# A change to a kernel

A Trainium2 kernel in raw Bass. Each change is traced through the code before it is run; then its result is given, and at the end why.

## The inputs

From the reference program:

~~~python
D_MODEL = 1024
BATCH = 1
SEQ = 256
DEPTH = 2
CTX_LEN = 256
GRID_W = 64
N_HEADS = 16
HEAD_DIM = D_MODEL // N_HEADS
D_FF = 2816
N_MIXERS = 2
NA_KH_MAX = 8
NA_KW = 16
NA_QC = 16
NA_KBW = 2 * NA_KW
CONV_W = 3
ROPE_BASE = 10000.0
N_MOD = 9
N_NA_LAYERS = (DEPTH + N_MIXERS - 1) // N_MIXERS
N_CONV_LAYERS = DEPTH // N_MIXERS
DN_ALPHA = (2.0 * DEPTH) ** 0.25
DN_BETA = (8.0 * DEPTH) ** -0.25
LN_EPS = 1e-6
N_META = 16
CHUNK = 128
PAD = CHUNK
ROPE_THETA = 10000.0
EPS = 1e-6
LB_FLOOR = 1e-30
RET_HEADS = 4
RET_DK = 128
RET_DV = 256
HG_HEADS = 8
HG_DK = 128
HG_DV = 128
DA_HEADS = 8
DA_DH = 64
DA_DV = 2 * DA_DH
N_BRANCH = 3
BRANCH_WIDTH = 1024
Q_BLOCK = 128
MASK_VALUE = -1e30
RET_QK_W = RET_HEADS * RET_DK
RET_V_W = RET_HEADS * RET_DV
HG_K_W = HG_HEADS * HG_DK
HG_V_W = HG_HEADS * HG_DV
DA_QK_W = DA_HEADS * 2 * DA_DH
DA_V_W = DA_HEADS * DA_DV
IN_WIDTH = sum(IN_SPLITS)
F32 = jnp.float32
_drawn_inputs = setup_inputs
def setup_inputs(seed=0):
    out = dict(first_inputs(seed))
    for name, value in second_inputs(seed + 1).items():
        if name != "x":
            out[name + "_2"] = value
    return out
def setup_inputs(seed=0):
    import zlib
    import numpy as np
    out = dict(_drawn_inputs(seed))
    spreads = {}
    factors = {'na_rpb': 26.951,
     'hg_lb_2': 13.119,
     'da_subln_g_2': 4.827,
     'norm_ffn_g_2': 2.842,
     'ffn_conv_b_2': 5.51,
     'norm_final_g_2': 8.114}
    for name, (base, spread) in spreads.items():
        noise = np.random.default_rng([zlib.crc32(name.encode()), seed]).standard_normal(out[name].shape)
        drawn = base * np.exp(spread * noise) if base else spread * noise
        out[name] = jnp.asarray(drawn.astype(out[name].dtype))
    for name, factor in factors.items():
        out[name] = (out[name] * factor).astype(out[name].dtype)
    return out
~~~

## The kernel

This version passes the check below. Parts that the changes do not touch are left out, as marked.

~~~python
from contextlib import ExitStack
import math
import numpy as np
import concourse.bass as bass
from concourse import mybir
F32 = mybir.dt.float32
F32R = mybir.dt.float32r
I32 = mybir.dt.int32
ALU = mybir.AluOpType
ACT = mybir.ActivationFunctionType
AX = mybir.AxisListType
P = 128
# ... lines 13 to 16 left out
SEQ = 256
# ... lines 18 to 20 left out
T2 = N_META + SEQ
# ... lines 22 to 29 left out
FIRST_PLACE = (0, 2, 1, 3)
# ... lines 31 to 33 left out
GRID_W, GRID_H = 64, SEQ // 64
RH = 4
HH = 8
DH = 8
# ... lines 38 to 116 left out
def gemm_steps(w):
    steps = []
    def add(name, units, src, layer=0, t0=0, T=SEQ, kch=SHALLOW, unroll=False):
        steps.append(dict(name=name, units=units, src=src, layer=layer, t0=t0, T=T, kch=kch, unroll=unroll))
    def plain(ap, col0=0):
        v = ap.rearrange("(k p) n -> p k n", p=P)
        def src(u, k0, nk):
# ... lines 124 to 127 left out
    def paired(ap, first, second):
        v = ap.rearrange("(k p) n -> p k n", p=P)
        def src(u, k0, nk):
# ... lines 131 to 133 left out
    for layer in range(DEPTH):
        for r in range(3):
            T = T1 if (layer, r) == (0, 0) else SEQ
            if r != 1:
                half = 0 if r == 0 else 1
# ... lines 139 to 155 left out
    for layer in range(DEPTH):
# ... lines 157 to 183 left out
    U, S = 0, 0
# ... lines 185 to 196 left out
RPB_W = 128
def two_block_kernel(nc, w, tokens, meta, cols_d, const1_d, const2_d, rpb_d, rpb_skew, out_d):
    steps, n_chunks = gemm_steps(w)
    ctx = ExitStack()
    with ctx:
# ... lines 202 to 214 left out
        R = Region(base)
# ... lines 216 to 223 left out
        ones = R.take("ones", [P, P])
# ... lines 225 to 231 left out
        A = Region(common_end)
# ... lines 233 to 261 left out
        NQ = A4.take("NQ", [P, KT, SEQ])
# ... lines 263 to 273 left out
        UP = A5.take("UP", [P, KT, SEQ + 2])
        CV = A5.take("CV", [P, KT, SEQ])
        A5.at = max(A5.at, e1_end)
        con2 = Region(arena // 32 * 32 - 4 * NC2 - 32).take("con2", [P, NC2])
        B = Region(common_end)
# ... lines 279 to 290 left out
        EX = B.take("EX", [P, KT, T2])
        MI = B.take("MI", [P, 24, T2])
        MJ = B.take("MJ", [P, 8, T2])
# ... lines 294 to 309 left out
        PS = ctx.enter_context(nc.psum_tensor("PS", [P, 8, PW], F32))
# ... lines 311 to 323 left out
        s_act = sem("act_epilogue")
# ... lines 325 to 354 left out
        for s in steps:
            s["act0"], s["mid0"], s["hid0"], s["gb0"], s["part0"] = act, mid, hid, gb, parts
            s["wide"] = s["name"] in ("glu", "res") and s["T"] == SEQ
# ... lines 358 to 364 left out
        def gate_sums(p):
            return GU[:, 2 * p:2 * p + 2, SEQ:2 * SEQ]
# ... lines 367 to 376 left out
        def behind(eng, s, split, epilogue, second=None, between=None, after=None, ahead_of=None):
            def two(i, first=False):
                for p in range(2):
                    u = 2 * i + p
                    *early, (S_last, slot_last, nk_last, more) = ahead(s, i, p)
                    for S, slot, nk, wanted in early:
# ... lines 383 to 423 left out
        def sm(name, c=0):
            names = ("ag", "ag_", "gate", "gate_", "xg", "xb", "ab", "ab_", "lbm0", "lbm1", "olb0", "olb1",
                     "sub", "lam", "t0", "t1", "t2", "t3")
            at = names.index(name + "_" * c) * KT
            return small[:, at:at + KT]
        def smcol(name, n, c=0, w=1):
            names = ("ag", "ag_", "gate", "gate_", "xg", "xb", "ab", "ab_", "lbm0", "lbm1", "olb0", "olb1",
                     "sub", "lam", "t0", "t1", "t2", "t3")
            return small[:, bass.ds(names.index(name + "_" * c) * KT + n, w)]
        turns_done, pairs_done = [0], [0]
        SUM_BANK, VAR_BANK, COL_BANK, ROW_BANK = 4, 5, 5, 6
        def bank(p, j, n=1):
            return PS[:, 2 * p + j:2 * p + j + n, :]
        def ones_pair(b, src, T, v):
            for k in (2 * v, 2 * v + 1):
                last = nc.tensor.matmul(PS[:, b, 0:T], ones[:], src[:, k, 0:T], start=(k == 0), stop=(k == KT - 1))
            return last
        def keep_busy(pe, n, bank=2):
            for _ in range(n):
                nc.tensor.matmul(PS[:, bank, 0:2 * P].rearrange("p (a t) -> p a t", a=2), ones[:], bc(ident, 2),
# ... lines 444 to 446 left out
        def ones_sum(dst, src, n):
            for k in range(n):
                last = nc.tensor.matmul(dst, ones[:], src[:, k, :], start=(k == 0), stop=(k == n - 1))
# ... lines 450 to 458 left out
        def gate_room(s, n):
            if s["name"] == "gate" and s["tile"] == 16:
                return MI[:, bass.ds(16 + n, 2), :]
# ... lines 462 to 493 left out
        s_dx = sem("da_masked_and_max")
# ... lines 495 to 515 left out
        s_osq = sem("head_squared")
        s_filled = sem("first_gate_tile_multiplied")
        s_fill = sem("gate_logits_copied")
        s_oms = sem("head_square_sum")
        s_oln = sem("head_log")
# ... lines 521 to 545 left out
        def half_first(layer, n):
            return 6 * layer + 2 * n
# ... lines 548 to 553 left out
        def head_rdev(n, half):
            if n == 0:
                return MJ[:, 2 * half:2 * half + 2, :]
            return (MJ[:, 0:8, :] if n == 1 else MI[:, 16:24, :])[:, 4 * half:4 * half + 4, :]
        def pair_rdev(n, v):
            if n == 0:
                return bc(MJ[:, v, :], 2)
            return (MJ[:, 0:8, :] if n == 1 else MI[:, 16:24, :])[:, 2 * v:2 * v + 2, :]
        def tail_logs(act, layer, n, half):
            rs = head_rdev(n, half)
            bias, scale = epsc[:, 0:1], 1.0 / (256 if n == 0 else 128)
            if n < 2:
                act.wait_ge(s_oms, oms_first(layer, n) + 2 * half + 2)
                b, w_ = ((2, 0)[half], 2) if n == 0 else (4 * half, 4)
# ... lines 568 to 577 stand in the diff
            act.wait_ge(s_oln, half_first(layer, n) + (2 if n == 2 else half + 1))
            rs = head_rdev(n, half)
            nc.scalar.activation(rs, rs, ACT.Exp, scale=-0.5).then_inc(s_ord, 1)
        def tail_high(act, layer, n, v):
            act.wait_ge(s_ot, pair_first(layer, n) + v + 1)
            nc.scalar.copy(OH[:, 2 * v:2 * v + 2, :], EX[:, 2 * v:2 * v + 2, :]).then_inc(s_oth, 1)
        def tail_scale(dve, layer, n, v):
            dve.wait_ge(s_ord, half_first(layer, n) + v // 2 + 1)
            y = EX[:, 2 * v:2 * v + 2, :]
# ... lines 587 to 591 left out
        def tail_low(dve, layer, n, v):
            dve.wait_ge(s_oth, pair_first(layer, n) + v + 1)
            t = slice(2 * v, 2 * v + 2)
            nc.vector.tensor_tensor(OL[:, t, :], EX[:, t, :], OH[:, t, :].bitcast(F32),
                                    ALU.subtract).then_inc(s_tail_low, 1)
        def values_pe(pe, s, n):
            t0, wd = CHUNKS[n]
            src = (MI[:, 8:16, :], MJ, MI[:, 16:24, :])[s["values"]]
# ... lines 600 to 603 left out
            for f in range(KT):
                last = nc.tensor.transpose(PS[0:wd, 4 + f // 4, (f % 4) * P:(f % 4 + 1) * P],
                                           src[:, f, t0:t0 + wd], ident)
            last.then_inc(s_vt, 1)
        def values_act(act, s, n):
            t0, wd = CHUNKS[n]
            act.wait_ge(s_vt, 3 * (3 * s["layer"] + s["values"]) + n + 1)
            nc.scalar.copy(VT[0:wd, n, :].rearrange("p (a t) -> p a t", a=2), PS[0:wd, 4:6, :]).then_inc(s_vc, 1)
        def rope_first(s):
            return 24 * s["layer"] + (8 if s["at"] == 7168 else 0)
        def rope_pe(pe, s, tiles, freed):
# ... lines 615 to 617 left out
            for u in tiles:
                if first + u >= 2:
                    pe.wait_ge(s_rope1, first + u - 1)
                nc.tensor.matmul(PS[:, 6 + u % 2, 0:T2], rot, MI[:, u, :], start=True, stop=True).then_inc(s_rot, 1)
        def rope_dve(dve, s, tiles):
            first = rope_first(s)
            sin = cc("sin_d" if s["at"] == 7168 else "sin_r")
            for u in tiles:
# ... lines 626 to 628 left out
                nc.vector.tensor_tensor(EX[:, u % 2, :], PS[:, 6 + u % 2, 0:T2], sin,
                                        ALU.mult).then_inc(s_rope1, 1)
            for u in tiles:
                dve.wait_ge(s_rope1, first + u + 1)
                dve.wait_ge(s_ropec, first + u + 1)
                nc.vector.tensor_tensor(MI[:, u, :], MI[:, u, :], EX[:, u % 2, :], ALU.add).then_inc(s_rope2, 1)
        def rope_pool(pool, s, n):
            first = rope_first(s)
            cos = cc("cos_d" if s["at"] == 7168 else "cos_r")
            for u in range(n):
                pool.wait_ge(s_rot, first + u + 1)
                nc.gpsimd.tensor_tensor(MI[:, u, :], MI[:, u, :], cos, ALU.mult).then_inc(s_ropec, 1)
        def ret_pe(pe, layer, U_end, early):
            pe.wait_ge(s_free, U_end + 2)
            u0, hh0 = 3 * RH * layer, tail_first(layer, 0)
            pe.wait_ge(s_rope2, 24 * layer + 8)
            pe.wait_ge(s_vc, 3 * (3 * layer + 1))
            for u in range(3 * RH):
                h, n = divmod(u, 3)
                t0, wd = CHUNKS[n]
                if u >= 4:
                    pe.wait_ge(s_rd, u0 + u - 3)
                nc.tensor.matmul(PS[0:wd, ret_bank(u), 0:T2 - t0], MI[:, 4 + h, t0:t0 + wd], MI[:, h, t0:T2],
                                 start=True, stop=True).then_inc(s_rs, 1)
            def square_sum(h):
                pe.wait_ge(s_osq, hh0 + h + 1)
                ones_sum(PS[:, (2, 3, 0, 1)[h], 0:T2], MI[:, 8 + 2 * h:10 + 2 * h, :], 2).then_inc(s_oms, 1)
            for h in range(RH):
                pe.wait_ge(s_rd, u0 + 3 * (h if h < 2 else RH - 1) + 3)
# ... lines 658 to 665 left out
            early(0)
            square_sum(RH - 1)
            early(1)
            early(2)
            early(3)
            pe.wait_ge(s_oln, half_first(layer, 0) + 2)
# ... lines 672 to 675 left out
        def ret_act(act, layer, early_split, early_gate):
            for h in range(RH):
                act.wait_ge(s_oev, evac_first(layer, 0) + h + 1)
                b = ret_out_bank(h)
                nc.scalar.activation(MI[:, 8 + 2 * h:10 + 2 * h, :], PS[:, b:b + 2, 0:T2],
                                     ACT.Square).then_inc(s_osq, 1)
            tail_logs(act, layer, 0, 0)
            early_split(0)
            tail_logs(act, layer, 0, 1)
            tail_exps(act, layer, 0, 0)
            tail_exps(act, layer, 0, 1)
            early_split(1)
            early_gate(0)
            tail_high(act, layer, 0, 0)
            early_split(2)
            tail_high(act, layer, 0, 1)
            tail_high(act, layer, 0, 2)
            early_gate(1)
            tail_high(act, layer, 0, 3)
            early_split(3)
# ... lines 696 to 700 left out
        def ret_dve(dve, link, layer, early_split, early_gate):
            u0 = 3 * RH * layer
            dve.wait_ge(s_dec, RH * (layer + 1))
            for h in range(RH):
                for n, (t0, wd) in enumerate(CHUNKS):
                    dve.wait_ge(s_rs, u0 + 3 * h + n + 1)
# ... lines 707 to 710 left out
            hh0 = tail_first(layer, 0)
            for h in range(RH):
                dve.wait_ge(s_o, hh0 + h + 1)
                b = ret_out_bank(h)
                nc.vector.tensor_tensor(EX[:, 2 * h:2 * h + 2, :], PS[:, b:b + 2, 0:T2],
                                        MI[:, 16 + 2 * h:18 + 2 * h, :], ALU.mult).then_inc(s_oev, 1)
            early_split(0)
            tail_scale(dve, layer, 0, 0)
            tail_scale(dve, layer, 0, 1)
            early_split(1)
            early_gate(0)
            tail_scale(dve, layer, 0, 2)
            tail_low(dve, layer, 0, 0)
            early_split(2)
            tail_scale(dve, layer, 0, 3)
            tail_low(dve, layer, 0, 1)
            tail_low(dve, layer, 0, 2)
            early_gate(1)
            tail_low(dve, layer, 0, 3)
# ... lines 730 to 735 stand in the diff
        def lambda_act(act, layer):
            act.wait_ge(s_lams, layer + 1)
            nc.scalar.activation(sm("t1")[:, 0:2], PS[:, 6, 0:2], ACT.Exp).then_inc(s_lame, 1)
        def lambda_products(layer):
            lp = COLS["lam"] + 4 * layer
# ... lines 741 to 750 left out
        def da_bank(h):
            return 5 + 2 * (h % 2)
        def da_weights(u):
            return flat(MG[:, 2 + 2 * (u % 2):4 + 2 * (u % 2), :])
        def da_pe(pe, s, U_end, early):
            layer = s["layer"]
            pe.wait_ge(s_free, U_end + 2)
            u0, hh0 = DU * layer, tail_first(layer, 2)
            rope_pe(pe, s, (14, 15), U_end + 2)
            pe.wait_ge(s_vc, 3 * (3 * layer + 3))
            def scores(u):
                h, n = DA[u]
                b, w_ = 2 * (u % 2), da_width(u)
                if u >= 2:
                    pe.wait_ge(s_dx, u0 + u - 1)
                pe.wait_ge(s_rope2, 24 * layer + 17 + (h if n < 2 else 4 * h + 3))
                if n < 2:
                    for m in range(2):
                        r = slice(64 * m, 64 * m + 64)
                        last = nc.tensor.matmul(PS[:, b + m, 0:w_], MI[r, h, n * P:(n + 1) * P], MI[r, 8 + h, 0:w_],
                                                start=True, stop=True)
                else:
                    for x in range(4):
                        for m in range(2):
                            r = slice(64 * m, 64 * m + 64)
                            last = nc.tensor.matmul(PS[32 * x:32 * x + 32, b + m, 0:T2],
                                                    MI[r, 4 * h + x, T2 - 32:T2], MI[r, 8 + 4 * h + x, :],
                                                    start=True, stop=True)
                last.then_inc(s_ds, 1)
            def outs(u):
                h, n = DA[u]
                pe.wait_ge(s_dc, u0 + u + 1)
                if n == 0 and h >= 2:
                    pe.wait_ge(s_osq, hh0 + h - 1)
# ... lines 785 to 787 left out
                for c in range(n + 1):
                    last = nc.tensor.matmul(PS[:, da_bank(h), n * P:(n + 1) * P], VT[:, c, f],
# ... lines 790 to 793 left out
                for c, (k0, kw) in enumerate(CHUNKS):
                    at = c * P + 32 * (h % 4) + 16
                    last = nc.tensor.matmul(PS[:, da_bank(h), SEQ:T2], VT[0:kw, c, f], RS[0:kw, h // 4, at:at + 16],
                                            start=(c == 0), stop=(c == 2))
                last.then_inc(s_o, 1)
            def transposes(u):
                pe.wait_ge(s_dw, u0 + u + 1)
                if u:
                    pe.wait_ge(s_dc, u0 + u)
                for c in range(DA[u][1] + 1):
# ... lines 804 to 809 stand in the diff
                if t >= 6 and DA[t - 6][1] < 2:
# ... lines 811 to 827 stand in the diff
            def weights_free(u):
                x = u - 2 if DA[u - 2][1] < 2 else u - 4
                if x >= 0 and DA[x][1] < 2:
                    h, n = DA[x]
                    if n:
                        act.wait_ge(s_o, hh0 + h + 1)
                    else:
                        act.wait_ge(s_dp, DH * layer + h + 1)
            for t in range(DU + 7):
                if 5 <= t < DU + 5:
                    u = t - 5
                    h, n = DA[u]
                    act.wait_ge(s_dt, u0 + u + 1)
                    if n < 2:
                        weights_free(u)
                        nc.scalar.copy(da_weights(u)[:, 0:(n + 1) * P], PS[:, 4, 0:(n + 1) * P]).then_inc(s_dc, 1)
                    else:
                        nc.scalar.copy(RS[:, h, 0:2 * P], PS[:, 4, 0:2 * P])
                        nc.scalar.copy(RS[0:N_META, h, 2 * P:3 * P],
                                       PS[0:N_META, 4, 2 * P:3 * P]).then_inc(s_dc, 1)
                if 2 <= t < DU + 2:
                    u = t - 2
                    act.wait_ge(s_dx, u0 + u + 1)
                    for m in range(2):
                        e = MJ[:, 2 * (u % 4) + m, 0:da_width(u)]
                        last = nc.scalar.activation(e, e, ACT.Exp, bias=dst[:, u % 4, m:m + 1], scale=-1.0,
                                                    accum_out=dst[:, u % 4, 2 + m:3 + m])
                    last.then_inc(s_de, 1)
# ... lines 856 to 887 stand in the diff
                    w_ = da_width(u)
                    dve.wait_ge(s_de, u0 + u + 1)
                    st = dst[:, u % 4, :]
                    link(nc.vector.reciprocal(st[:, 2:4], st[:, 2:4]))
                    if u >= 2:
                        dve.wait_ge(s_dt, u0 + u - 1)
# ... lines 894 to 898 left out
                if 1 <= t <= DU:
                    u = t - 1
                    n, w_ = DA[u][1], da_width(u)
                    dve.wait_ge(s_ds, u0 + u + 1)
                    if u >= 4:
                        dve.wait_ge(s_dw, u0 + u - 3)
                    mask = con2[:, C2["dmask"] + n * T2:C2["dmask"] + n * T2 + w_]
                    for m in range(2):
                        last = nc.vector.tensor_tensor_reduce(MJ[:, 2 * (u % 4) + m, 0:w_],
                                                              PS[:, 2 * (u % 2) + m, 0:w_], mask,
# ... lines 909 to 918 stand in the diff
            for v in range(4):
                tail_low(dve, layer, 2, v)
                if v < 2:
                    tail_scale(dve, layer, 2, v + 2)
        NL = len(LEVELS)
        Q_, CBT, K_ = MI[:, 0:8, :], MI[:, 8:16, :], MI[:, 16:24, :]
# ... lines 925 to 970 left out
        def hg_pe(pe, layer, U_end, early):
# ... lines 972 to 976 left out
            early(0)
            for n in range(NL):
                if n == 1:
                    early(1)
# ... lines 981 to 984 left out
            early(2)
            pe.wait_ge(s_hk, NPICK * (layer + 1))
            pe.wait_ge(s_ha, a + HA_LEVEL + NL + 2)
            for n in range(2):
                for h in range(HH):
                    last = nc.tensor.transpose(PS[:, 2 * n + h // 4, (h % 4) * P:(h % 4 + 1) * P],
                                               EX[:, h, n * P:(n + 1) * P], ident)
# ... lines 992 to 999 left out
            early(3)
            pe.wait_ge(s_hd, d + HDV)
            pe.wait_ge(s_hp, p + HPO)
            u0 = tail_first(layer, 1)
# ... lines 1004 to 1016 left out
            def square_sums(v):
                pe.wait_ge(s_osq, u0 + v + 1)
                for x in range(2):
                    last = nc.tensor.matmul(PS[:, hg_out_bank(v) + x, 0:T2], ones[:], QB[:, 2 * v + x, :],
                                            start=True, stop=True)
                last.then_inc(s_oms, 1)
# ... lines 1023 to 1029 left out
            pe.wait_ge(s_oln, half_first(layer, 1) + 1)
# ... lines 1031 to 1037 left out
        def hg_logs(act, layer):
            act.wait_ge(s_hf, 4 * (layer + 1))
            nc.scalar.activation(EX[:], EX[:], ACT.Ln)
# ... lines 1041 to 1044 left out
        def level_exps(act, layer, n):
            act.wait_ge(s_hr, NL * layer + n + 1)
            act.wait_ge(s_hp, HPO * layer + 2 + n)
            x = (EX, MJ)[n % 2]
# ... lines 1049 to 1057 left out
        def hg_act(act, layer, early_split, early_gate, early_logits):
# ... lines 1059 to 1067 left out
            nc.scalar.activation(EX[:, :, 0:2 * P], EX[:, :, 0:2 * P], ACT.Exp).then_inc(s_ha, 1)
            for n in range(2):
                act.wait_ge(s_ht, t + LEVEL_PE + n + 1)
                nc.scalar.copy(KDT[:, n, :].rearrange("p (a t) -> p a t", a=2),
                               PS[:, 2 * n:2 * n + 2, :]).then_inc(s_ha, 1)
            early_split(0)
            early_gate(0)
            early_gate(1)
            early_split(1)
            for v in range(4):
                act.wait_ge(s_oev, evac_first(layer, 1) + v + 1)
                b = hg_out_bank(v)
                nc.scalar.activation(QB[:, 2 * v:2 * v + 2, :], PS[:, b:b + 2, 0:T2], ACT.Square).then_inc(s_osq, 1)
            tail_logs(act, layer, 1, 0)
            early_split(2)
            tail_logs(act, layer, 1, 1)
            tail_exps(act, layer, 1, 0)
            tail_exps(act, layer, 1, 1)
            early_split(3)
# ... lines 1087 to 1092 left out
        def left_exponents(pool, layer, n):
# ... lines 1094 to 1099 left out
            left, _, _ = halves((EX, MJ)[n % 2][:], LEVELS[n])
# ... lines 1101 to 1128 left out
        def hg_gates(dve, link, layer, n):
# ... lines 1130 to 1139 left out
            link(nc.vector.tensor_scalar(EX[:, n:n + 2, :], f, 2.0 ** -60, None, ALU.max))
            nc.vector.tensor_scalar(f, f, 2.0 ** 60, 1.0, ALU.mult, ALU.min).then_inc(s_hf, 1)
        def hg_cumulate(dve, link, layer):
            dve.wait_ge(s_ha, HAC * layer + 1)
            link(nc.vector.tensor_tensor(CBT, CBT, EX[:], ALU.add))
# ... lines 1145 to 1156 left out
        def right_exponents(dve, layer, n):
# ... lines 1158 to 1163 left out
            _, er, _ = halves((EX, MJ)[n % 2][:], LEVELS[n])
            _, cr, ref = halves(CBT, LEVELS[n])
            nc.vector.tensor_tensor(er, cr, ref, ALU.subtract).then_inc(s_hr, 1)
        def level_operands(dve, layer, n):
            s = LEVELS[n]
            el, er, _ = halves((EX, MJ)[n % 2][:], s)
# ... lines 1170 to 1178 left out
        def hg_dve(dve, link, layer, early_split, early_gate):
# ... lines 1180 to 1194 left out
            def pick_level(n, c):
# ... lines 1196 to 1202 left out
                for t0, wd, src in parts:
                    src = src.rearrange("p a (h t) -> p (a h) t", t=wd)
                    mask = con2[0:wd, m:m + wd].bitcast(I32)
                    last = nc.vector.copy_predicated(right_half(AM[0:wd, :, t0:t0 + wd], s),
                                                     bc(right_half(mask, s), HH), right_half(src, s))
                last.then_inc(s_hk, 1)
            def end_exponents():
                c2 = CBT[:, :, 0:2 * P].rearrange("p h (c t) -> p h c t", c=2)
                ref = bass.AP(c2.tensor, c2.offset + P - 1, [c2.ap[0], [T2, KT], [P, 2], [0, P]])
                e2 = EX[:, :, 0:2 * P].rearrange("p h (c t) -> p h c t", c=2)
# ... lines 1213 to 1237 left out
            early_split(0)
# ... lines 1239 to 1241 left out
            u0 = tail_first(layer, 1)
            for v in range(4):
                dve.wait_ge(s_o, u0 + v + 1)
# ... lines 1245 to 1281 left out
        def na_values_act(act, h):
            n, a = divmod(h, 2)
            act.wait_ge(s_nvt, h + 1)
            nc.scalar.copy(NV[:, n, a * PW:(a + 1) * PW], PS[:, SUM_BANK, :]).then_inc(s_nvc, 1)
# ... lines 1286 to 1353 left out
        def na_act(act):
            for t in range(NU + 9):
# ... lines 1356 to 1359 left out
                if 5 <= t < NU + 5:
                    u = t - 5
                    if u % 4 != 1:
# ... lines 1363 to 1365 left out
                        nc.scalar.copy(PT[:, u % 4, :], PS[:, 2 + u % 2, :]).then_inc(s_nc, 1)
# ... lines 1367 to 1371 left out
                if t >= 12 and t % 4 == 0:
                    hp = (t - 12) // 4
                    act.wait_ge(s_no, 2 * hp + 2)
                    nc.scalar.copy(XH[:, hp, 0:SEQ], PS[:, 6 + hp % 2, 0:SEQ]).then_inc(s_no_high, 1)
        def na_dve(dve, link):
            for t in range(NU + 9):
# ... lines 1378 to 1399 left out
                if t < NU:
# ... lines 1401 to 1405 left out
                    b = TBZ[:, at:at + SEQ]
                    b = bass.AP(b.tensor, b.offset, [b.ap[0], [NH * 6 * GRID_W - at, 2], [1, SEQ]])
# ... lines 1408 to 1415 left out
        def na_low(dve, hp):
            dve.wait_ge(s_no_high, hp + 1)
            nc.vector.tensor_tensor(XL[:, hp, 0:SEQ], PS[:, 6 + hp % 2, 0:SEQ], XH[:, hp, 0:SEQ].bitcast(F32),
                                    ALU.subtract).then_inc(s_no_low, 1)
        def na_pool(pool):
            cos = bc(con1[:, C1["cos"]:C1["cos"] + SEQ], 2)
# ... lines 1422 to 1430 left out
        def rms_pe_pair(pe, m, v):
            if m and v == 3:
                pe.wait_ge(s_sqacc, 5 * m)
                nc.tensor.matmul(PS[:, VAR_BANK, 0:T2], ones[:], rms_squares(m)[:, 0, :], start=True, stop=False)
# ... lines 1435 to 1443 left out
        def rms_act(act, m):
# ... lines 1445 to 1449 left out
            if m < 4:
                for k in range(0, KT, 2):
                    act.wait_ge(s_rmod, KT * m + k + 2)
                    nc.scalar.copy(NHh[:, k:k + 2, :], TN[:, k:k + 2, :]).then_inc(s_rxh, 1)
# ... lines 1454 to 1467 left out
        def _(sp):
# ... lines 1469 to 1472 left out
            def load(dst, loaded, parts):
                for src, ks, ns in parts:
                    sp.dma_start(dst[:, ks, ns], src).then_inc(loaded, 16)
            def load_ada(dst, loaded, n, c):
                for x, src in enumerate(ada_src(n, c)):
                    d = dst[:, 2 * x:2 * x + 2, :].rearrange("p a n -> p (a n)")
                    sp.dma_start(d, src).then_inc(loaded, 16)
# ... lines 1480 to 1490 left out
            def load_unit(s, u, p, S0):
                for c, (k0, nk) in enumerate(s["kch"]):
# ... lines 1493 to 1495 left out
                    if not isinstance(S, int) or S:
                        load(raw[:, slot], s_raw[slot], s["src"](u, k0, nk))
                    for A in issued_after(S):
                        load_part(A)
            for n in (0, 2, 1, 3):
                if n == 1:
                    load(raw[:, 0], s_raw[0], steps[0]["src"](0, *SHALLOW[0]))
# ... lines 1503 to 1517 left out
        def _(pe):
# ... lines 1519 to 1521 left out
            def ada_part(n, c):
                t, x = divmod(n, TURN)
                if n < ADA_FIRST:
                    src = raw0[:, 4 * FIRST_PLACE[n] + c]
# ... lines 1526 to 1528 left out
                else:
                    A = 4 * (n - ADA_FIRST) + c
                    src = parts_at[part_slot[A]]
# ... lines 1532 to 1535 left out
                for y in range(2):
                    k = 2 * c + y
                    h, g = divmod(k, 4)
                    last = nc.tensor.matmul(PS[32 * g:32 * g + 32, rows, :],
                                            SCW[:, k, SC0 - 2 * x:SC0 - 2 * x + 32],
                                            src[:, 2 * y:2 * y + 2, :].rearrange("p a n -> p (a n)"),
# ... lines 1542 to 1584 left out
            def early_piece(s, i):
# ... lines 1586 to 1589 left out
                if c == 0 and f:
                    pe.wait_ge(s_fill, 4 * s["layer"] + f)
# ... lines 1592 to 1602 left out
            for n_step, s in enumerate(steps):
# ... lines 1604 to 1630 left out
                        pe.wait_ge(s_hl, s["hid0"] + 2 * c)
                def gemm_unit(u, p, S, slot0):
                    kch = s["kch"]
                    for c, (k0, nk) in enumerate(kch):
                        pe.wait_ge(s_low, S + c + 5)
                        rows_ready(u, c, k0 + nk)
# ... lines 1637 to 1643 stand in the diff
                                ada_columns(0)
                            out = bank(p, j)[:, :, t0:T].rearrange("p a n -> p (a n)")
                            for k in range(nk):
                                wh = high[:, slot, k, j * P:(j + 1) * P]
                                wl = low[:, slot, k, j * P:(j + 1) * P]
                                xh, xl = mh[:, k0 + k, t0:T], ml[:, k0 + k, t0:T]
# ... lines 1650 to 1670 left out
                def sum_pair(v):
                    pe.wait_ge(s_acc, 5 * (norms + 1))
                    nc.tensor.matmul(PS[:, SUM_BANK, 0:T], ones[:], row_acc(T), start=True, stop=False)
# ... lines 1674 to 1680 left out
                else:
                    if s.get("norm") and norms == 0:
                        pe.wait_ge(s_ones, 1)
                    for u in range(s.get("begun", 0), s["units"]):
                        gemm_unit(u, u % 2, s["S0"] + nch * u, slot_of(s, u % 2, 0))
                        if s["U0"] + u - 1 in turn_unit:
                            ada_columns(turn_unit.index(s["U0"] + u - 1))
# ... lines 1688 to 1715 left out
                if s.get("rms"):
                    pe.wait_ge(s_free, U_end + 2)
                    keep_busy(pe, 2)
                    rms_pe_pair(pe, rmss, 3)
                    rmss += 1
                    if rmss < 5:
                        keep_busy(pe, 5)
# ... lines 1723 to 1728 stand in the diff
                if name == "q":
                    na_pe(pe, U_end)
                if "mixer" in s:
                    (ret_pe, hg_pe, da_pe)[s["mixer"]](pe, s if s["mixer"] == 2 else s["layer"], U_end,
                                                       lambda x: (early_piece if s["mixer"] == 2 else early_chunk)(
                                                           steps[n_step + 1], x))
        @block.scalar
        def _(act):
            norms = rmss = 0
            def split_high(S, slot, nk):
                act.wait_ge(s_raw[slot], 8 * (S - slot) + 32)
                act.wait_ge(s_chunk, S + 1)
                nc.scalar.copy(high[:, slot, 0:nk, :], raw[:, slot, 0:nk, :]).then_inc(s_high, 1)
            def split_x_high(m, pairs=range(0, KT, 2)):
                for k in pairs:
                    act.wait_ge(s_modd, KT * m + k + 2)
                    T = T1 if m < 2 else SEQ
                    nc.scalar.copy(XH[:, k:k + 2, 0:T], TQ[:, k:k + 2, 0:T]).then_inc(s_xh, 1)
# ... lines 1747 to 1763 left out
            def early_sigmoid(u, s):
                if s["n"] == 2:
                    act.wait_ge(s_fill, 4 * s["layer"] + 2 * u + 2)
                    room = merge_room(2, u)
                    nc.scalar.activation(room, room, ACT.Sigmoid).then_inc(s_act, 1)
                    return
                if s["n"] == 1 and u == 0:
                    room = merge_room(1, 0)
                    act.wait_ge(s_logits, s["layer"] + 1)
                    nc.scalar.activation(room, room, ACT.Sigmoid).then_inc(s_act, 1)
# ... lines 1774 to 1776 left out
                nc.scalar.activation(merge_room(s["n"], u), PS[:, b:b + 2, 0:T2], ACT.Sigmoid).then_inc(s_act, 1)
            def early_logits(s):
                b = early_bank(1, 0)
                act.wait_ge(s_chunk, s["S0"] + 6)
                nc.scalar.copy(merge_room(1, 0), PS[:, b:b + 2, 0:T2]).then_inc(s_logits, 1)
            for n_step, s in enumerate(steps):
                name, T = s["name"], s["T"]
                def epilogue(u, p):
                    U = s["U0"] + u
                    done = s["S0"] + len(s["kch"]) * (u + 1) + 4
                    if name == "glu" and wide(s, u):
                        act.wait_ge(s_chunk, done)
                        ps = bank(p, 0, 2).rearrange("p a (x n) -> p a x n", x=2)
                        nc.scalar.copy(gate_sums(p), ps[:, :, 1, :]).then_inc(s_act, 1)
                    elif name == "glu":
                        act.wait_ge(s_hl, s["hid0"] + u + 1)
                        act.wait_ge(s_chunk, done)
                        nc.scalar.activation(SG[:, p:p + 1, 0:T], bank(p, 0)[:, :, 0:T],
                                             ACT.Sigmoid).then_inc(s_act, 1)
                    elif name == "cgate":
                        act.wait_ge(s_chunk, done)
                        act.wait_ge(s_free, U + 1)
                        nc.scalar.copy(SG[:, p:p + 1, 0:T], bank(p, 0)[:, :, 0:T]).then_inc(s_act, 1)
                    elif name in ("gate", "mgate"):
                        act.wait_ge(s_chunk, done)
                        room = merge_room(s["n"], u) if name == "mgate" else gate_room(s, 2 * u)
                        nc.scalar.activation(room, bank(p, 0, 2)[:, :, 0:T],
                                             ACT.Sigmoid).then_inc(s_act, 1)
                    elif name == "forget":
                        act.wait_ge(s_chunk, done)
                        ps = bank(p, 0, 2)[:, :, 0:T]
                        nc.scalar.activation(MI[:, bass.ds(8 + 2 * u, 2), :], ps, ACT.Sigmoid).then_inc(s_act, 1)
                        nc.scalar.activation(MI[:, bass.ds(16 + 2 * u, 2), :], ps, ACT.Sigmoid,
                                             scale=-1.0).then_inc(s_act, 1)
                    elif name == "conv":
# ... lines 1812 to 1814 left out
                        for j in range(2):
                            ft = FT * j + u
                            nc.scalar.activation(CB[:, 2 * p + j:2 * p + j + 1, :], bank(p, j)[:, :, 0:T], ACT.Identity,
                                                 bias=col("conv_b", s["layer"] * 2 * FT + ft),
                                                 scale=col("conv_w", (3 * s["layer"] + 2) * 2 * FT + ft)
                                                 ).then_inc(s_act, 1)
                def conv_high(u, p):
                    act.wait_ge(s_gb, s["gb0"] + u + 1)
                    nc.scalar.copy(G2H[:, bass.ds(u, 1), :], SG2[:, 2 + p:3 + p, :]).then_inc(s_hh, 1)
                def second(u, p):
                    U = s["U0"] + u
                    if name == "glu":
                        act.wait_ge(s_free, U + 3)
                        if wide(s, u):
                            act.wait_ge(s_hl, s["hid0"] + u + 1)
                            nc.scalar.activation(SG[:, p:p + 1, 0:T], gate_sums(p)[:, 0:1, :],
                                                 ACT.Sigmoid).then_inc(s_act, 1)
                            act.wait_ge(s_mid, s["mid0"] + 2 * u + 2)
                        nc.scalar.copy(GH[:, bass.ds(u, 1), 0:T], SG[:, p:p + 1, 0:T]).then_inc(s_hh, 1)
                    elif name == "bgate":
                        act.wait_ge(s_free, U + 3)
                        nc.scalar.copy(GH[:, bass.ds(2 * u, 2), 0:T],
                                       SG[:, p, :].rearrange("p (a t) -> p a t", a=2)).then_inc(s_hh, 1)
                    elif name == "conv":
                        act.wait_ge(s_free, U + 3)
                        nc.scalar.activation(SG2[:, p:p + 1, :], CB[:, 2 * p:2 * p + 1, :],
                                             ACT.Sigmoid).then_inc(s_act, 1)
# ... lines 1842 to 1846 left out
                if rows_due is not None:
                    def between(m=rows_due):
                        residual_rows(m, SEQ)
# ... lines 1850 to 1869 left out
                    level_exps(act, s["layer"], 0)
# ... lines 1871 to 1908 left out
                if name == "branch" and s["n"] == 2:
                    for hf in range(2):
                        k = slice(4 * hf, 4 * hf + 4)
                        act.wait_ge(s_yadd, 8 * s["layer"] + 2 * hf + 6)
                        nc.scalar.copy(NHh[:, k, :], Y[:, k, :]).then_inc(s_yh, 1)
        @block.vector
        def _(dve):
# ... lines 1916 to 1946 left out
            def modulated(hf, src, T):
                for k in range(4 * hf, 4 * hf + 4):
                    for c in range(T // SEQ):
                        t = slice(c * SEQ, (c + 1) * SEQ)
                        last = nc.vector.tensor_scalar(TQ[:, k, t], src[:, k, t], sm("ag", c)[:, k:k + 1],
# ... lines 1952 to 1958 left out
            def modulate(m, src, T, before):
                for hf in range(2):
                    before(hf)
                    modulated(hf, src, T)
# ... lines 1963 to 1975 left out
            def ada_turns(U):
                if U in turn_unit:
                    ada_rows(turn_unit.index(U))
                if U - 1 in turn_unit:
                    ada_modulation(turn_unit.index(U - 1))
# ... lines 1981 to 1992 left out
            nc.vector.memset(ones[:], 1.0).then_inc(s_ones, 1)
# ... lines 1994 to 2014 left out
            first_columns(1)
            modulated(1, X, T1)
            x_low(0, 1, T1)
            for S in range(2, NSLOT):
                split_low(S, S, 4)
# ... lines 2020 to 2026 stand in the diff
                name, T = s["name"], s["T"]
                if name == "cgate":
                    nc.vector.memset(UP[:, :, 0:SEQ + 2:SEQ + 1], 0.0)
                def epilogue(u, p):
                    U = s["U0"] + u
                    done = s["S0"] + len(s["kch"]) * (u + 1) + 4
                    if name == "glu" and wide(s, u):
                        sums = gate_sums(p)
                        dve.wait_ge(s_act, s["act0"] + 2 * u + 1)
# ... lines 2036 to 2038 left out
                    elif name == "res":
# ... lines 2040 to 2050 left out
                        for j in range(2):
                            for c in range(T // SEQ):
                                t = slice(c * SEQ, (c + 1) * SEQ)
# ... lines 2054 to 2066 left out
                    elif name == "cgate":
                        f = bass.ds(u, 1)
                        dve.wait_ge(s_act, s["act0"] + u + 1)
                        nc.vector.tensor_tensor(UP[:, f, 1:SEQ + 1], SG[:, p:p + 1, 0:T],
                                                bank(p, 1)[:, :, 0:T], ALU.mult).then_inc(s_free, 1)
                        dve.wait_ge(s_free, U + 3)
                        for tap in range(3):
                            w_tap = col("sc_w", tap * KT + u)
                            x = UP[:, f, tap:tap + SEQ]
# ... lines 2076 to 2088 left out
                    elif name == "store":
                        dve.wait_ge(s_chunk, done)
                        dst = MJ[:, bass.ds(2 * u, 2), :] if s["tile"] == 24 else MI[:, bass.ds(s["tile"] + 2 * u, 2), :]
                        nc.vector.tensor_copy(dst, bank(p, 0, 2)[:, :, 0:T]).then_inc(s_free, 1)
                    elif name == "gate":
                        dve.wait_ge(s_act, s["act0"] + u + 1)
                        d = gate_room(s, 2 * u)
                        nc.vector.tensor_tensor(d, d, bank(p, 0, 2)[:, :, 0:T], ALU.mult).then_inc(s_free, 1)
                    elif name in ("forget", "mgate"):
                        n = 2 if name == "forget" else 1
                        dve.wait_ge(s_act, s["act0"] + n * (u + 1))
# ... lines 2100 to 2118 left out
                    elif name == "conv":
                        for j in range(2):
                            ft = FT * j + u
                            ps = bank(p, j)
                            dve.wait_ge(s_act, s["act0"] + 3 * u + j + 1)
# ... lines 2124 to 2134 left out
                def second(u, p):
                    if name == "glu" and wide(s, u):
                        sg, sums = SG[:, p:p + 1, 0:T], gate_sums(p)
                        dve.wait_ge(s_act, s["act0"] + 2 * u + 2)
# ... lines 2139 to 2141 left out
                    elif name == "conv":
                        dve.wait_ge(s_act, s["act0"] + 3 * u + 3)
# ... lines 2144 to 2149 left out
                def glu_hidden(u, p):
                    sg = SG[:, p:p + 1, 0:T]
                    dve.wait_ge(s_act, s["act0"] + u + 1)
# ... lines 2153 to 2230 left out
        def _(pool):
# ... lines 2232 to 2274 left out
            for s in steps:
# ... lines 2276 to 2290 left out
                if s["name"] == "res" and s["layer"] == 0 and s["r"] == 0:
# ... lines 2292 to 2294 left out
                    for j in range(6):
                        pool.wait_ge(s_free, U_end + 3 + j // 2)
                        for rp in range(2):
                            src = bass.AP(rpb_skew.tensor, (1 - rp + j) * RPB_W + GRID_W - 1,
                                          [[NH * 7 * RPB_W - 1, GRID_W], [7 * RPB_W, NH], [1, GRID_W]])
                            pool.dma_start(TB[64 * rp:64 * rp + 64, :, j, :], src).then_inc(s_bias, 16)
# ... lines 2301 to 2316 left out
def kernel(**inputs):
# ... lines 2318 to 2340 left out
    out = nc.dram_tensor("out_dram", (P, KT, SEQ), F32, kind="ExternalOutput").ap()
# ... lines 2342 to 2345 left out
    return np.ascontiguousarray(got.transpose(2, 1, 0).reshape(1, SEQ, D))
~~~

## The check

Each version is built for the chip and then run in the instruction-level simulator with its race detector on. The run must end, and the outputs must be finite and agree with the reference within bounds. A version can fail by a data race, a semaphore race, a deadlock, NaN or inf, wrong values, a read of memory that it has not written, or a refusal by the build. The simulator fills memory that was never written with NaN and refuses most reads of bytes that still belong to an earlier tile.

## Change 1, to the kernel above

~~~diff
--- before.py
+++ after.py
@@ -568,10 +568,10 @@
                 nc.scalar.activation(rs, PS[:, b:b + w_, 0:T2], ACT.Ln, bias=bias, scale=scale).then_inc(s_oln, 1)
                 return
             act.wait_ge(s_oms, oms_first(layer, 2) + (2, 5)[half])
-            src = PS[:, 4 + 2 * half:6 + 2 * half, :].rearrange("p b (h t) -> p (b h) t", h=2)
+            src = PS[:, 2 + 2 * half:4 + 2 * half, :].rearrange("p b (h t) -> p (b h) t", h=2)
             last = nc.scalar.activation(rs[:, :, 0:SEQ], src, ACT.Ln, bias=bias, scale=scale)
             if half:
-                last = nc.scalar.activation(MI[:, 16:24, SEQ:T2], PS[:, 3, 0:P].rearrange("p (h t) -> p h t", h=DH),
+                last = nc.scalar.activation(MI[:, 16:24, SEQ:T2], PS[:, 6, 3 * P:4 * P].rearrange("p (h t) -> p h t", h=DH),
                                             ACT.Ln, bias=bias, scale=scale)
             last.then_inc(s_oln, 1)
         def tail_exps(act, layer, n, half):
@@ -730,6 +730,9 @@
             early_split(3)
         DA = [(g, 2) if x < 0 else (4 * g + x // 2, x % 2) for g in range(2) for x in range(-1, DH)]
         DU = len(DA)
+        DA_PIECES = (1, 2, 6, 9, 13, 16, 19, 22)
+        DA_FILLS = (4, 11, 17, 23)
+        DA_SPLITS = (12, 14, 21, 23)
         def lambda_pe(pe, layer):
             pe.wait_ge(s_lamp, layer + 1)
             nc.tensor.matmul(PS[:, 6, 0:2], ones[:], sm("t0")[:, 0:2], start=True, stop=True).then_inc(s_lams, 1)
@@ -804,6 +807,10 @@
                     k0, kw = CHUNKS[c]
                     last = nc.tensor.transpose(PS[0:kw, 4, c * P:(c + 1) * P], MG[:, u % 2, k0:k0 + kw], ident)
                 last.then_inc(s_dt, 1)
+            def head_sums(x):
+                pe.wait_ge(s_osq, hh0 + 2 * x + 2)
+                nc.tensor.matmul(PS[:, 2 + x, :].rearrange("p (h t) -> p h t", h=2), ones[:],
+                                 MI[:, 16 + 2 * x:18 + 2 * x, 0:SEQ], start=True, stop=True).then_inc(s_oms, 1)
             for t in range(DU + 6):
                 if t < DU:
                     scores(t)
@@ -811,17 +818,18 @@
                     outs(t - 6)
                 if 4 <= t < DU + 4:
                     transposes(t - 4)
-                if 2 <= t < 18 and t % 2 == 0:
-                    if t == 2:
+                if t in DA_PIECES:
+                    if t == DA_PIECES[0]:
                         pe.wait_ge(s_rope1, 24 * layer + 24)
-                    early((t - 2) // 2)
+                    early(DA_PIECES.index(t))
+                if t in (20, 21):
+                    pe.wait_ge(s_dx, u0 + DU)
+                    head_sums(t - 20)
             pe.wait_ge(s_dc, u0 + DU)
+            head_sums(2)
+            head_sums(3)
             pe.wait_ge(s_fill, 4 * (layer + 1))
-            for x in range(4):
-                pe.wait_ge(s_osq, hh0 + (7 if x < 2 else 8))
-                nc.tensor.matmul(PS[:, 4 + x, :].rearrange("p (h t) -> p h t", h=2), ones[:],
-                                 MI[:, 16 + 2 * x:18 + 2 * x, 0:SEQ], start=True, stop=True).then_inc(s_oms, 1)
-            nc.tensor.matmul(PS[:, 3, 0:P].rearrange("p (h t) -> p h t", h=DH), ones[:], MI[:, 16:24, SEQ:T2],
+            nc.tensor.matmul(PS[:, 6, 3 * P:4 * P].rearrange("p (h t) -> p h t", h=DH), ones[:], MI[:, 16:24, SEQ:T2],
                              start=True, stop=True).then_inc(s_oms, 1)
         def da_act(act, layer, early_split, early_gate):
             u0, hh0 = DU * layer, tail_first(layer, 2)
@@ -856,32 +864,36 @@
                 if t >= 7 and DA[t - 7][1] == 1:
                     h = DA[t - 7][0]
                     act.wait_ge(s_o, hh0 + h + 1)
-                    nc.scalar.copy(EX[:, h, :], PS[:, da_bank(h), 0:T2])
+                    if h < DH - 1:
+                        nc.scalar.copy(EX[:, h, :], PS[:, da_bank(h), 0:T2])
                     nc.scalar.activation(MI[:, 16 + h, :], PS[:, da_bank(h), 0:T2], ACT.Square).then_inc(s_osq, 1)
-                if t in (5, 9, 13, 17):
-                    x = (t - 5) // 4
+                    if h == DH - 1:
+                        nc.scalar.copy(EX[:, h, :], PS[:, da_bank(h), 0:T2])
+                if t == 22:
+                    tail_logs(act, layer, 2, 0)
+                if t in DA_FILLS:
+                    x = DA_FILLS.index(t)
                     if x % 2:
                         act.wait_ge(s_chunk, merge_step(layer, 2)["S0"] + x + 5)
                     else:
                         act.wait_ge(s_filled, 2 * layer + x // 2 + 1)
                     nc.scalar.copy(GR[:, x, :], PS[:, 6, 0:T2]).then_inc(s_fill, 1)
-                if 18 <= t < 22:
-                    early_split(t - 18)
-            early_gate(0)
-            early_gate(1)
-            for half in range(2):
-                tail_logs(act, layer, 2, half)
+                if t in DA_SPLITS:
+                    early_split(DA_SPLITS.index(t))
+            tail_logs(act, layer, 2, 1)
             for half in range(2):
                 tail_exps(act, layer, 2, half)
             for v in range(4):
                 tail_high(act, layer, 2, v)
+            early_gate(0)
+            early_gate(1)
         def merge_step(layer, n):
             return next(s for s in steps if s["name"] == "mgate" and s["layer"] == layer and s["n"] == n)
         def da_dve(dve, link, s, early_split, early_gate):
             layer = s["layer"]
             u0 = DU * layer
             for t in range(DU + 4):
-                if t == 4:
+                if t == 0:
                     rope_dve(dve, s, (14, 15))
                 if 3 <= t < DU + 3:
                     u = t - 3
@@ -909,10 +921,10 @@
                                                               -(64 ** -0.5), -NEG, ALU.add, ALU.min,
                                                               dst[:, u % 4, m:m + 1])
                     last.then_inc(s_dx, 1)
-                if t >= 19:
-                    early_split(t - 19)
+                if t in DA_SPLITS:
+                    early_split(DA_SPLITS.index(t))
+            early_gate(0)
             early_split(3)
-            early_gate(0)
             early_gate(1)
             tail_scale(dve, layer, 2, 0)
             tail_scale(dve, layer, 2, 1)
@@ -1637,7 +1649,7 @@
                         if c == 0:
                             pe.wait_ge(s_free, s["U0"] + u + 1)
                             if name == "mgate" and s["n"] == 2 and u == 3:
-                                pe.wait_ge(s_oln, half_first(s["layer"], 2) + 2)
+                                pe.wait_ge(s_oln, half_first(s["layer"], 2) + 1)
                         slot = (slot0 + c) % NSLOT
                         for j in range(2):
                             if isinstance(S, int) and S + c == 0 and j == 1:
@@ -1723,6 +1735,7 @@
                         pe.wait_ge(s_rrd, rmss)
                         keep_busy(pe, 5)
                 if name == "mgate" and s["n"] == 2:
+                    pe.wait_ge(s_oln, half_first(s["layer"], 2) + 2)
                     keep_busy(pe, 7, 6)
                 if name == "branch" and s["n"] == 2:
                     keep_busy(pe, 7, 6)
@@ -2020,7 +2033,10 @@
             def early_low(x, s):
                 split_low(s["S0"] + NSLOT + x, x, 4)
             def early_free(u, s):
-                dve.wait_ge(s_act, s["act0"] + u + 1)
+                if s["n"] == 2:
+                    dve.wait_ge(s_fill, 4 * s["layer"] + 2 * u + 2)
+                else:
+                    dve.wait_ge(s_act, s["act0"] + u + 1)
                 dve.wait_ge(s_free, s["U0"] + u + 2)
                 dve.sem_inc(s_free, 1)
             for n_step, s in enumerate(steps):
~~~

### Trace

1. Inventory, in the diff's order.
- `tail_logs`, n=2: reads banks 2:4 (half 0) and 4:6 (half 1). The 16-column part is read from bank 6, columns 384:512.
- New schedule tuples `DA_PIECES`, `DA_FILLS`, `DA_SPLITS`.
- New `head_sums(x)`: waits `s_osq`, writes bank 2+x, increments `s_oms`.
- PE loop: pieces at new trips, `head_sums` 0 and 1 at t=20,21, 2 and 3 after the loop, the last sum into bank 6.
- `da_act`: copy and square swapped for head 7, half-0 logs at t=22, fills and splits moved, `early_gate` moved to the end.
- `da_dve`: rope at t=0, splits at 12, 14, 21, and the gates reordered around split 3.
- PE mgate: unit 3 waits `s_oln` +1. The +2 wait comes after the units, before `keep_busy`.
- `early_free`, n=2: waits `s_fill` 4L+2u+2 instead of `s_act`.

2. Unit table. DU=18: u=0 (0,2), 1 (0,0), 2 (0,1), ..., 8 (3,1), 9 (1,2), 10 (4,0), ..., 16 (7,0), 17 (7,1). The n=1 units are 2, 4, 6, 8, 11, 13, 15, 17, so ACT squares heads 0..7 at t=9, 11, 13, 15, 18, 20, 22, 24. The PE loop runs t=0..23, ACT t=0..24, DVE t=0..21.

3. Do head sums overwrite live score banks? Scores use banks `2 * (u % 2)` and the next one, so u=17 sits in 2,3. `pe.wait_ge(s_dx, u0 + DU)` needs the DVE reduction of u=17, issued at DVE t=18. No score is issued at PE t≥18. Banks 2,3 are free for x=0,1.

4. Bank 4 (x=2) held the transposes. `pe.wait_ge(s_dc, u0 + DU)` stands ahead of `head_sums(2)`, so ACT has copied the last one. Bank 5 (x=3) held head 6 (`da_bank(6)`=5). `s_osq` ≥ hh0+8 comes after head 6's copy and square in ACT's strict FIFO, with the increment on a completed instruction. That wait covers both reads.

5. Head 7: the square increments `s_osq` before the EX copy reads bank 7. Could PE write bank 7 meanwhile? After that increment PE writes bank 5, then bank 6, then mgate units in banks 0..3. The +2 `s_oln` wait follows, and it is incremented after the copy on ACT. Bank 7 has no printed writer in the gap. EX tile 7 is read by `tail_scale` only after `s_ord`, which is later still on ACT.

6. Bank 6: the last sum follows `pe.wait_ge(s_fill, 4 * (layer + 1))`, so all four GR copies have read it. Its output is 8×16=128 columns, equal to 384:512. `start=True` clears the bank's bits, but no group is open there. The later `keep_busy(pe, 7, 6)` would write the same bank while ACT reads it; the new `pe.wait_ge(s_oln, ... + 2)` precedes it.

7. `s_oms` counts: sums 0,1 give +2, sums 2,3 and the tail give +5, matching `(2, 5)[half]`. Half-0 logs overwrite MI[16:20, 0:256], the operand of sums 0,1, which +2 shows complete. The tail sum reads only SEQ:T2 of those tiles. Half 1 overwrites MI 20:24 and the SEQ:T2 part after +5.

8. Does the t=22 log wait close a cycle? ACT t=22 needs PE t=21. PE t=20: `outs(14)` wants `s_dc` 15 (ACT t=19) and `s_osq` 5 (ACT t=18); `transposes(16)` wants `s_dw` 17 (DVE t=19). PE t=21: `outs(15)` wants `s_dc` 16 (ACT 20); `transposes(17)` wants `s_dw` 18 (DVE t=20) and `s_dc` 17 (ACT 21). Sum 1 wants `s_osq` 4 (ACT 15). Nothing reaches ACT 22, so no cycle forms.

9. Pieces sit at PE t=1, 2 | 6, 9 | 13, 16 | 19, 22, two per tile. Tile f waits `s_fill` 4L+f.
- t=6 wants the ACT t=4 fill, which wants the piece of PE t=2, `s_dx` 3 (DVE t=3) and `s_ds` 3 (PE t=2).
- t=13 wants ACT t=11: `s_dt` 7 (PE t=10), `s_dx` 10 (DVE t=10), the head-1 outs (PE t=10), and chunk S0+6 (the piece at t=9).
- t=19 wants ACT t=17: the piece at t=16, `s_dt` 13 (PE 16), `s_dx` 16 (DVE 16).
- The last fill, ACT t=23, wants chunk S0+8 from PE t=22, whose `outs(16)` wants `s_dc` 17 (ACT 21) and `s_osq` 6 (ACT 20).
All go backwards. Which increment `early_piece` makes per tile is left out; the fill waits fit one `s_filled` per even tile and chunk increments on odd tiles.

10. Splits: `split_high` waits `s_chunk` S+1 with S=S0+4+x, that is S0+5+x, reached by pieces 2, 3, 6, 7 at PE t=6, 9, 19, 22. ACT splits at 12, 14, 21, 23 follow them. DVE splits presumably wait for the high part (those lines are left out): DVE t=12 then waits ACT t=12, which needs `s_dx` 11 (DVE 11) and `s_dt` 8 (PE 11, `s_dw` 8 at DVE 10). DVE t=14 waits ACT t=14: `s_dt` 10 from PE t=13, which needs `s_dx` 12 and `s_dw` 10, both emitted before the DVE t=12 split. DVE t=21 waits ACT t=21: `s_dt` 17, PE t=20, `s_dw` 17 at DVE 19. Split 3 comes after the DVE loop and waits ACT 23. No cycle.

11. Rope at DVE t=0: its `s_rot` comes from `rope_pe(pe, s, (14, 15), ...)` before the PE loop, and the Pool half waits only on `s_rot`. PE t=1 waits `s_rope1` 24L+24, which is the increment of u=15 (24L+8+16). It precedes the first piece's write to bank 6. Bank 7 is first used by head 1 after that. EX tiles 0,1 serve as scratch before ACT's first EX copy at t=9, ordered through later scores and `s_o`.

12. `early_free` no longer waits for the sigmoid. Does DVE read GR rooms too early? These early `s_free` increments release only PSUM, and the fill copy shows that read done. The DVE mgate epilogue waits `s_act` act0+(u+1) for u=2,3, so +3 implies both early sigmoids, since ACT is in order. The branch step's use of the rooms comes later on DVE; its lines are left out. ACT's moved `early_gate` needs only `s_fill`, already met.

13. mgate units: units 0,1 appear to be the begun ones (four tiles filled). Unit 2 uses banks 0,1, last read before `s_dx` DU. Unit 3 uses banks 2,3, held by half-0 logs, which `half_first + 1` covers. Half 1 reads 4, 5, 6, untouched by either unit in the printed lines. Whether an `ada_columns` turn (bank 5) falls after unit 3 is set in lines left out.

14. Forecast: no fault follows from the printed lines. The riskiest new access is `head_sums` into banks 2,3 inside the loop, closed by `pe.wait_ge(s_dx, u0 + DU)`, with reuse closed by `s_oln` +1. The remaining doubt is in unseen GR aliasing and the turn placement. The change is expected to pass.

Verdict before the run: it passes the check (chance of passing: 82 in 100).

### Result

The version passed the check. It also gave the right result on a Trainium2 chip.

## Why change 1 passed

A near version failed with a data race:

~~~text
PsumBankConflict: PSUM bank conflict (core 0): PE WRITE(PS) and the earlier Activation READ(PS) both use PSUM bank 6, partitions 0-31, and nothing orders them: the earlier instruction is Activation instruction #1068 and engine PE is only synchronized with Activation instructions through #1065.
Prior Instruction I-20287 : ACT Activation out=[dt.float32@MI_102_set+4608:[[6528, 128], [272, 8], [1, 16]]] in=[dt.float32@PS_set+3456:[[4096, 128], [1, 128]], dt.float32@epsc_59_set:[[2, 128], [1, 1]], 0.0078125, 0] func=ActivationFunctionType.Ln  update:S[head_log]++1
[cut]
~~~

From that version to this one:

~~~diff
--- before.py
+++ after.py
@@ -1736,4 +1736,5 @@
                         keep_busy(pe, 5)
                 if name == "mgate" and s["n"] == 2:
+                    pe.wait_ge(s_oln, half_first(s["layer"], 2) + 2)
                     keep_busy(pe, 7, 6)
                 if name == "branch" and s["n"] == 2:
~~~

The easiest place to break was bank 6. After the change the last head sum writes `PS[:, 6, 3 * P:4 * P]`, and ACT reads it in the half-1 logs. After the mgate units PE issues `keep_busy(pe, 7, 6)`, whose matmuls write columns 0:256 of that bank. The columns are disjoint, but the Trainium skill's PSUM page says collisions go by bank and quadrant, not address. The closing line is `pe.wait_ge(s_oln, half_first(s["layer"], 2) + 2)`, since the second `s_oln` increment sits on that Ln.

The near version differs only by lacking this wait. Its message names an ACT Ln reading PS+3456 = 6·512 + 384, writing MI+4608 = 16·272 + 256, and updating `head_log`: exactly the half-1 tail. The PE instruction is not named; it is likely the `keep_busy` matmul. Before the change, unit 3 waited for +2, which also covered `keep_busy`, and the tail lay in bank 3. Lowering that wait to +1 suffices for banks 2 and 3, which only half 0 reads, but leaves half 1 uncovered.

In banks 2 to 5, `head_sums` is held by `s_dx` DU, `s_dc` DU and `s_osq`.

The trace in hindsight. Step 6 decided it: it names `keep_busy(pe, 7, 6)` as a writer of the bank ACT still reads, and closes it with the new +2 wait, the very line the near version lacks. Step 13 adds why +1 is enough for unit 3. Steps 9, 10, 12 and 13 rested partly on left-out lines (`early_piece`, the early split's slots, the rooms' later use, the `ada_columns` turns). The pass settles those doubts for the checked program; the chip run gave the right result too.

To carry over. When a PSUM result moves to another bank and a wait is lowered or moved, list every later writer of the new bank, busy-work matmuls on other columns included, and find the wait that orders each after the last read.
